# A change to a kernel

A Trainium2 kernel in Tile. Each change is traced through the code before it is run; then its result is given, and at the end why.

## The inputs

From the reference program:

~~~python
D_MODEL = 1024
BATCH = 1
SEQ = 256
DEPTH = 2
N_MIXERS = 2
N_A_LAYERS = (DEPTH + 1) // 2
N_B_LAYERS = DEPTH // 2
CHUNK = 128
GATE_WIDTH = D_MODEL
GATE_GROUPS = 8
GATE_GROUP_DIM = GATE_WIDTH // GATE_GROUPS
WINDOW_DILATIONS = ((128, 1), (512, 4), (2048, 16))
N_DIL_GROUPS = len(WINDOW_DILATIONS)
ATT_HEADS = 8
HEAD_DIM = 64
ATT_WIDTH = ATT_HEADS * HEAD_DIM
N_BUCKETS = 32
MAX_EXACT = N_BUCKETS // 2
REL_MAX_DISTANCE = max(w for w, _ in WINDOW_DILATIONS)
D_FF = 4 * D_MODEL
EPS = 1e-6
NEG_INF = -1e30
CHUNK_2 = 64
POOL_WINDOWS = (2, 4, 8, 16)
N_POOL_GROUPS = len(POOL_WINDOWS)
POOL_GROUP_DIM = D_MODEL // N_POOL_GROUPS
CONV_WIDTH = 3
D_FF_2 = ((8 * D_MODEL // 3 + 255) // 256) * 256
N_SUB = 3
N_MOD = 3
RMS_EPS = 1e-6
N_POOL_LAYERS = (DEPTH + 1) // 2
N_CONV_LAYERS = DEPTH // 2
_drawn_inputs = setup_inputs
def setup_inputs(seed=0):
    out = dict(first_inputs(seed))
    for name, value in second_inputs(seed + 1).items():
        if name != "x":
            out[name + "_2"] = value
    return out
def setup_inputs(seed=0):
    import zlib
    import numpy as np
    out = dict(_drawn_inputs(seed))
    spreads = {}
    factors = {'a_ln_b': 4.474}
    for name, (base, spread) in spreads.items():
        noise = np.random.default_rng([zlib.crc32(name.encode()), seed]).standard_normal(out[name].shape)
        drawn = base * np.exp(spread * noise) if base else spread * noise
        out[name] = __import__('jax').numpy.asarray(drawn.astype(out[name].dtype))
    for name, factor in factors.items():
        out[name] = (out[name] * factor).astype(out[name].dtype)
    return out
~~~

## The kernel

This version passes the check below. Parts that the changes do not touch are left out, as marked.

~~~python
import math
from contextlib import ExitStack
import numpy as np
import concourse.bass as bass
import concourse.tile as tile
from concourse import mybir
from concourse.masks import make_identity
from concourse._compat import with_exitstack
F32 = mybir.dt.float32
F32R = mybir.dt.float32r
AF = mybir.ActivationFunctionType
ALU = mybir.AluOpType
AX = mybir.AxisListType
PSUM = bass.MemoryType.PSUM
P = 128
T = 256
D = 1024
KD = D // P
EPS = 1e-6
NEG = -1e30
# ... lines 21 to 42 stand in the diff
        for kind, j in self.events:
            if kind == "h":
                o += [(up, l * self.n + u) for u in range(self.head)]
            elif kind == "u":
                o.append((up, l * self.n + j))
            elif kind in "dr":
                while got * 2 < (j + 1) * self.per:
# ... lines 50 to 52 left out
MLP = Plan(16, 2, 2, 3, 3)
GLU = Plan(22, 1, 2, 3, 6)
# ... lines 55 to 57 left out
def two_blocks(ctx: ExitStack, tc: tile.TileContext, a, out):
    nc = tc.nc
    V, S, G, PE = nc.vector, nc.scalar, nc.gpsimd, nc.tensor
    keep = ctx.enter_context(tc.tile_pool(name="keep", bufs=1))
    wraw = ctx.enter_context(tc.tile_pool(name="wraw", bufs=RAW))
# ... lines 63 to 70 stand in the diff
    ps_w = ctx.enter_context(tc.tile_pool(name="ps_w", bufs=4, space=PSUM))
    dram = ctx.enter_context(tc.tile_pool(name="dram", bufs=1, space=bass.MemoryType.DRAM))
    def bank_a():
        return ps_a.tile([P, 512], F32, tag="acc", name="acc")
    def bank_w():
        return ps_w.tile([P, 512], F32, tag="wk", name="wk")
    def acc_banks():
        return [[bank_a() for _ in range(2)] for _ in range(2)]
    x = keep.tile([P, 2, D], F32, name="x")
    for t in range(2):
        nc.sync.dma_start(x[:, t, :], a["x"][t * P:(t + 1) * P, :])
    vecs = keep.tile([P, N_VEC, KD], F32, name="vecs")
# ... lines 83 to 94 stand in the diff
    S.activation(cond, vecs[:, V_C, :], AF.Silu)
    order = []
    def add(name, first, n):
        order.extend((name, first + u) for u in range(n))
    add("a_in", 0, 8)
    add("a_out", 0, 4)
    order.extend(MLP.order("w_up", "w_down", 0))
# ... lines 102 to 116 left out
    merged = []
# ... lines 118 to 126 left out
    st = {"load": 0, "done": 0, "used": 0, "split": 0, "live": 0}
    raws, ready, mods, ada_acc = {}, {}, {}, {}
    later = []
    def load_to(n):
        while st["load"] < min(n, len(merged)):
            i = st["load"]
            _, name, idx = merged[i]
            r = wraw.tile([P, UNIT], F32, tag="raw", name="raw")
            r = r[:, :a[name].shape[2]]
# ... lines 136 to 173 stand in the diff
            for h in range(2):
                n = r.shape[1] // 2
                hi = whi_p.tile([P, HALF], F32R, tag="whi", name="whi")[:, :n]
                lo = wlo_p.tile([P, HALF], F32R, tag="wlo", name="wlo")[:, :n]
                part = r[:, h * n:(h + 1) * n]
                S.activation(hi, part, AF.Copy)
                V.tensor_tensor(lo, part, hi.bitcast(F32), op=ALU.subtract)
                w.append((hi, lo))
            ready[st["split"]] = w
            st["split"] += 1
            st["live"] += 2
            return
        v, part = divmod(idx, 4)
        if part == 0:
            acc = adap.tile([P, D], F32, tag="acc", name="ada_acc")
            G.memset(acc, 0.0)
            S.dma_start(acc[0:1, :], a["ada_b"][v:v + 1, :])
            ada_acc[v] = acc
        acc = ada_acc[v]
        for k in range(2):
            c = part * 2 + k
# ... lines 195 to 201 stand in the diff
        while st["split"] <= u or (st["split"] < min(u + 1 + ahead, len(order)) and st["live"] + 2 <= HALVES):
            load_to(st["done"] + RAW)
            process(st["done"])
            st["done"] += 1
        assert st["live"] <= HALVES
        st["used"] += 1
        return ready.pop(u)
    def used(halves=2):
        st["live"] -= halves
    load_to(RAW)
    def spread(ap):
# ... lines 213 to 226 stand in the diff
        G.tensor_tensor(y, ms, mhalf, op=ALU.pow)
        z = sm.tile([P, 1], F32, tag="z", name="z")
        V.scalar_tensor_tensor(z, y, ms, y, op0=ALU.mult, op1=ALU.mult)
        V.tensor_scalar(z, z, -0.5, 1.5, op0=ALU.mult, op1=ALU.add)
# ... lines 231 to 288 stand in the diff
        return hi[:, at:at + 256], lo[:, at:at + 256]
    def up_unit(w, bank=bank_w):
        b = bank()
        for c in range(2):
            ps = b[:, c * T:(c + 1) * T]
            cs = slice(c * P, (c + 1) * P)
            for k in range(KD):
                hi, lo = cols(w, k)
                PE.matmul(ps, lhsT=hi[:, cs], rhs=hT_hi[:, k, :], start=(k == 0), stop=False)
                PE.matmul(ps, lhsT=hi[:, cs], rhs=hT_lo[:, k, :], start=False, stop=False)
                PE.matmul(ps, lhsT=lo[:, cs], rhs=hT_hi[:, k, :], start=False, stop=(k == KD - 1))
        used()
        return b
    class Head:
        def __init__(self, pool, name, first, n):
            self.pool, self.n = pool, n
# ... lines 305 to 313 stand in the diff
                if u % 2 == 0:
                    out_.append(bank_a())
                o = out_[-1][:, (u % 2) * 256:(u % 2 + 1) * 256]
                ks = slice(t * P, (t + 1) * P)
                for k in range(KD):
                    hi, lo = cols(w, k)
                    PE.matmul(o, lhsT=hT_hi[:, k, ks], rhs=hi, start=(k == 0), stop=False)
                    PE.matmul(o, lhsT=hT_hi[:, k, ks], rhs=lo, start=False, stop=False)
# ... lines 322 to 328 stand in the diff
                for i, b in enumerate(self.tiles[t]):
# ... lines 330 to 343 stand in the diff
            for n, o in enumerate(outs):
                PE.matmul(o, lhsT=hi, rhs=w[wi][:, n * width:(n + 1) * width], start=(start and wi == 0), stop=False)
        for n, o in enumerate(outs):
            PE.matmul(o, lhsT=lo, rhs=w[0][:, n * width:(n + 1) * width], start=False, stop=stop)
    def down(acc, items, first, last):
        n_i = len(items)
        for t in range(2):
            for n in range(2):
                cs = slice(n * 512, (n + 1) * 512)
                for i, (lhs, w) in enumerate(items):
# ... lines 354 to 375 stand in the diff
        def items(c):
            out_ = []
            for lhs in parts.pop(c):
                i = len_done[0]
                len_done[0] += 1
                if i // 2 not in dn_w:
                    dn_w[i // 2] = weights(dn, l * plan.n_dn + i // 2)
                out_.append((lhs, dn_w[i // 2][i % 2]))
            return out_
        len_done = [0]
        rest = []
        for kind, j in plan.events:
            if kind == "h":
                head = Head(pool, up, l * plan.n, plan.head)
# ... lines 390 to 407 stand in the diff
        V.memset(rb[32:33, :], NEG)
        S.dma_start(rb[0:32, :], a["rel_bias"])
        oh = pr.tile([33, 3, LINE], F32, name="oh")
        S.dma_start(oh, a["onehot"])
        for g in range(3):
            b = bank_w()
            PE.matmul(b[:8, :LINE], lhsT=rb[:, g * 8:(g + 1) * 8], rhs=oh[:, g, :], start=True, stop=True)
            ln = pr.tile([8, LINE], F32, tag="ln", name="ln")
            V.tensor_copy(ln, b[:8, :LINE])
            S.dma_start(line[g * 8:(g + 1) * 8, :], ln)
    with tc.tile_pool(name="mixa", bufs=1) as pa, tc.tile_pool(name="mixa2", bufs=2) as pa2:
# ... lines 419 to 429 stand in the diff
                    k = u * 2 + i
                    ks = slice(t * P, (t + 1) * P)
# ... lines 432 to 438 stand in the diff
            for n in range(2):
                S.activation(v[:, t, n * 512:(n + 1) * 512], acc[t][n], AF.Gelu, accum_out=s2[:, n:n + 1])
            mu = sm.tile([P, 1], F32, tag="mu", name="mu")
            V.tensor_scalar(mu, s2[:, 0:1], s2[:, 1:2], 1.0 / D, op0=ALU.add, op1=ALU.mult)
            V.tensor_scalar(v[:, t, :], v[:, t, :], mu, None, op0=ALU.subtract)
            r = rstd(v[:, t, :])
            scaled(v[:, t, :], v[:, t, :], r)
# ... lines 446 to 451 left out
        acc = acc_banks()
        bs3 = bs.rearrange("p (g t) -> p g t", g=KD)
        for c in range(KD):
            b = bank_w()
            for t in range(2):
                PE.matmul(b[:, t * P:(t + 1) * P], lhsT=v[:, t, c * P:(c + 1) * P], rhs=wsT[:, c, :], start=True, stop=True)
            g = pa2.tile([P, T], F32, tag="g", name="g")
            for t in range(2):
                V.tensor_tensor(g[:, t * P:(t + 1) * P], b[:, t * P:(t + 1) * P], bs3[:, c, :], op=ALU.add)
            V.tensor_tensor(g, g, uT[:, c, :], op=ALU.mult)
            split3(hT_hi[:, c, :], hT_lo[:, c, :], g)
        w = [z for u in range(4) for z in weights("a_out", u)]
# ... lines 464 to 472 stand in the diff
                V.tensor_tensor(r, r, r, op=ALU.mult)
                hi = pf.tile([P, 512], F32R, tag="hi", name="hi")
# ... lines 475 to 488 stand in the diff
                S.activation(v[:, t, 2 * i:2 * i + n, 0:256], b[:, :n * 256].rearrange("p (g c) -> p g c", g=n), AF.Copy)
        def v_pair(i):
            o = [bank_a() for _ in range(2)]
            for u in range(2):
                w = weights("qkv_v2", i * 2 + u)
                for k in range(u * 4, u * 4 + 4):
                    hi, lo = w[(k % 4) // 2]
                    cs = slice((k % 2) * 384, (k % 2 + 1) * 384)
# ... lines 497 to 500 left out
            at = 256 + i * P
            for t in range(2):
                S.activation(v[:, t, :, at:at + P], o[t][:, :384].rearrange("p (g c) -> p g c", g=3), AF.Copy)
        o_hi = pb.tile([P, 4, T], F32R, name="o_hi")
        o_lo = pb.tile([P, 4, T], F32R, name="o_lo")
        bias_t, qk, prob = {}, {}, {}
        def load_bias(h):
            t_ = bc.tile([P, 3, T], F32, tag="bc", name="bias")
# ... lines 509 to 511 left out
            bias_t[h] = t_
        def project(i):
            b = up_unit(weights("qkv_qk", i), bank_a)
            z = pb2.tile([P, 2, T], F32, tag="qk", name="qk", bufs=6)
# ... lines 516 to 521 stand in the diff
            bias = bias_t.pop(h)
            r0 = slice((h % 2) * 64, (h % 2) * 64 + 64)
            z = [qk[h // 2 * 3 + g] for g in range(3)]
            prob[h] = []
            for t in range(2):
                nk = (t + 1) * P
# ... lines 528 to 534 stand in the diff
                        PE.matmul(b[:, g * P:(g + 1) * P], lhsT=z[g][r0, 0, 0:P], rhs=z[g][r0, 1, 0:P], start=True, stop=True)
                    V.scalar_tensor_tensor(L, b[:, :384].rearrange("p (g k) -> p g k", g=3), 0.125, bias[:, :, P:T], op0=ALU.mult, op1=ALU.add)
                else:
                    for g in range(2):
                        PE.matmul(b[:, g * T:(g + 1) * T], lhsT=z[g][r0, 0, P:T], rhs=z[g][r0, 1, :], start=True, stop=True)
                    b2 = bank_w()
                    PE.matmul(b2[:, :T], lhsT=z[2][r0, 0, P:T], rhs=z[2][r0, 1, :], start=True, stop=True)
# ... lines 542 to 546 left out
                den = sm.tile([P, 1], F32, tag="den", name="den")
                S.activation(Lf, Lf, AF.Exp, bias=mx, scale=1.0, accum_out=den)
                V.reciprocal(den, den)
                V.tensor_scalar(Lf, Lf, den, None, op0=ALU.mult)
                prob[h].append(L)
        def values(h, oT):
# ... lines 553 to 572 stand in the diff
        w, items = [], []
        for hp in range(4):
            scores(2 * hp)
            scores(2 * hp + 1)
            if hp < 3:
                for i in range(3):
                    project(hp * 3 + 3 + i)
            if hp == 1:
                v_pair(0)
            elif hp == 3:
                v_pair(1)
                w = [z for u in range(2) for z in weights("b_out", u)]
                acc = acc_banks()
                items = [((o_hi[:, c, :], o_lo[:, c, :]), w[c]) for c in range(4)]
                down(acc, items[0:1], True, False)
# ... lines 588 to 609 stand in the diff
                S.activation(s, b[:, 0:T], AF.Silu)
                V.tensor_tensor(s, b[:, T:2 * T], s, op=ALU.mult)
                hi = pf.tile([P, T], F32R, tag="hi", name="hi")
# ... lines 613 to 621 stand in the diff
        acc = []
        def work(t):
            if t == 0:
# ... lines 625 to 630 stand in the diff
                    sh, nx = 1 << i, levels[g][i]
                    at = max(lo_, sh)
                    V.tensor_tensor(nx[:, :, at:hi_], cur[:, :, at:hi_], cur[:, :, at - sh:hi_ - sh], op=ALU.add)
                    if t == 0:
                        S.activation(nx[:, :, :sh], cur[:, :, :sh], AF.Copy)
                    cur = nx
                m = pf.tile([P, 2, P], F32, tag="m", name="m")
                V.scalar_tensor_tensor(m, cur[:, :, lo_:hi_], 1.0 / (2 << g), src[:, :, lo_:hi_], op0=ALU.mult, op1=ALU.subtract)
                if t == 0:
                    n = 16
                    V.tensor_tensor(m[:, :, :n], cur[:, :, :n], inv[:, g:g + 1, :].to_broadcast([P, 2, n]), op=ALU.mult)
                    V.tensor_tensor(m[:, :, :n], m[:, :, :n], src[:, :, :n], op=ALU.subtract)
                hi = pf.tile([P, 2, P], F32R, tag="mhi", name="mhi")
                lo = pf.tile([P, 2, P], F32R, tag="mlo", name="mlo")
                split3(hi, lo, m)
                o = acc[t][g // 2][:, (g % 2) * T:(g % 2 + 1) * T]
                for i in range(2):
# ... lines 648 to 665 stand in the diff
            bw.extend([b[:, 0:T], b[:, T:2 * T]])
            while len(bw) >= 3:
                c = len(parts)
                cg, vv, bg = bw[:3]
                del bw[:3]
                cs = pf.tile([P, T], F32, tag="cs", name="cs")
                S.activation(cs, cg, AF.Copy)
                uu = pf.tile([P, T], F32, tag="uu", name="uu")
                V.tensor_tensor(uu, vv, cs, op=ALU.mult)
                cv = pf.tile([P, T], F32, tag="cv", name="cv")
                V.tensor_scalar(cv, uu, vecs[:, V_CONV + 2, c:c + 1], None, op0=ALU.mult)
                V.scalar_tensor_tensor(cv[:, 1:], uu[:, :T - 1], vecs[:, V_CONV + 1, c:c + 1], cv[:, 1:], op0=ALU.mult, op1=ALU.add)
                V.scalar_tensor_tensor(cv[:, 2:], uu[:, :T - 2], vecs[:, V_CONV, c:c + 1], cv[:, 2:], op0=ALU.mult, op1=ALU.add)
                V.tensor_tensor(cv, bg, cv, op=ALU.mult)
                hi = pf.tile([P, T], F32R, tag="chi", name="chi", bufs=KD)
# ... lines 681 to 726 stand in the diff
    return min(31, 16 + int(math.log(max(d, 1) / 16) / math.log(2048 / 16) * 16))
def _onehot():
    oh = np.zeros((33, 3, LINE), np.float32)
    for g, (window, dil) in enumerate(WINDOW_DILATIONS):
# ... lines 731 to 737 left out
def _inv_cnt():
    pos = np.arange(1, 17, dtype=np.float32)
    return np.concatenate([np.float32(1.0) / np.minimum(pos, np.float32(w)) for w in (2, 4, 8, 16)])[None, :]
def _pack(i):
    def cols(w):
        n = w.shape[1] // 256
        return w.reshape(KD, P, n, 256).transpose(2, 1, 0, 3).reshape(n, P, UNIT)
    def rws(w):
# ... lines 746 to 753 stand in the diff
    o["ln_b"] = i["a_ln_b"].reshape(1, D)
    o["b_s"] = i["a_b_s"].reshape(1, D)
    o["w_s"] = i["a_w_s"][0].transpose(2, 0, 1)
# ... lines 757 to 798 left out
~~~

## The check

Each version is built for the chip and then run in the instruction-level simulator with its race detector on. The run must end, and the outputs must be finite and agree with the reference within bounds. A version can fail by a data race, a semaphore race, a deadlock, NaN or inf, wrong values, a read of memory that it has not written, or a refusal by the build. The simulator fills memory that was never written with NaN and refuses most reads of bytes that still belong to an earlier tile. Tile gives a tile its slot at its first write; tiles of one tag take their slots in the order in which the code first writes them, while other ready work may be reordered; a deadlock over slots is found when the kernel is built.

## Change 1, to the kernel above

~~~diff
--- before.py
+++ after.py
@@ -21,22 +21,26 @@
 UNIT = 2048
 HALF = 1024
 NF2 = 22
-V_MIX, V_MLP, V_N2, V_CONV, V_C, V_POOL = 0, 2, 4, 10, 13, 14
-N_VEC = 15
+V_CONV, V_C = 0, 3
+N_VEC = 4
 WINDOW_DILATIONS = ((128, 1), (512, 4), (2048, 16))
 LINE = 384
 class Plan:
     def __init__(self, n, per, lag, head, tail):
         self.n, self.per, self.head = n, per, head
         self.n_dn = n * per // 2
-        ev = [("h", 0), ("u", head), ("x", 0)]
+        ev = [("h", 0)]
         at = 0
-        for j in range(head + 1, n + lag):
-            if j < n:
-                ev.append(("u", j))
-            while at <= j - lag:
-                ev.append(("d" if at < n - tail else "r", at))
-                at += 1
+        for i in range(n - head):
+            ev.append(("u", head + i))
+            if i < head:
+                ev.append(("x", i))
+            goal = i if i < head else head + i - lag + 1
+            for _ in range(2):
+                if at < min(goal, n - tail):
+                    ev.append(("d", at))
+                    at += 1
+        ev += [("d" if c < n - tail else "r", c) for c in range(at, n)]
         self.events = ev
     def order(self, up, dn, l):
         o, got = [], 0
@@ -63,8 +67,8 @@
     whi_p = ctx.enter_context(tc.tile_pool(name="whi", bufs=HALVES))
     wlo_p = ctx.enter_context(tc.tile_pool(name="wlo", bufs=HALVES))
     adap = ctx.enter_context(tc.tile_pool(name="adap", bufs=2))
-    modp = ctx.enter_context(tc.tile_pool(name="modp", bufs=6))
-    bc = ctx.enter_context(tc.tile_pool(name="bc", bufs=2))
+    modp = ctx.enter_context(tc.tile_pool(name="modp", bufs=2))
+    bc = ctx.enter_context(tc.tile_pool(name="bc", bufs=3))
     sm = ctx.enter_context(tc.tile_pool(name="sm", bufs=4))
     nrm = ctx.enter_context(tc.tile_pool(name="nrm", bufs=1))
     ps_a = ctx.enter_context(tc.tile_pool(name="ps_a", bufs=4, space=PSUM))
@@ -83,12 +87,16 @@
     S.dma_start(vecs, a["vecs"])
     ident = keep.tile([P, P], F32, name="ident")
     make_identity(nc, ident)
-    ones = keep.tile([P, 1], F32, name="ones")
-    V.memset(ones, 1.0)
+    pick = keep.tile([P, KD, KD], F32R, name="pick")
+    pick32 = keep.tile([P, KD, KD], F32, name="pick32")
+    V.memset(pick32, 0.0)
+    for k in range(KD):
+        V.memset(pick32[:, k, k:k + 1], 1.0)
+    V.tensor_copy(pick, pick32)
     mhalf = keep.tile([P, 1], F32, name="mhalf")
     V.memset(mhalf, -0.5)
     warm = keep.tile([P, 1], F32, name="warm")
-    G.tensor_tensor(warm, ones, mhalf, op=ALU.pow)
+    G.tensor_tensor(warm, pick32[:, 0, 0:1], mhalf, op=ALU.pow)
     hT_hi = keep.tile([P, KD, T], F32R, name="hT_hi")
     hT_lo = keep.tile([P, KD, T], F32R, name="hT_lo")
     cond = keep.tile([P, KD], F32, name="cond")
@@ -136,38 +144,33 @@
             nc.sync.dma_start(r, a[name][idx])
             raws[i] = r
             st["load"] += 1
-    def finish_vec(v, acc):
+    def finish_vec(v, acc, hi, lo):
         l, j = divmod(v, 9)
         sub, kind = divmod(j, 3)
-        b = bank_w()
-        for k in range(KD):
-            PE.matmul(b[:, k:k + 1], lhsT=acc[:, k * P:(k + 1) * P], rhs=ones, start=True, stop=True)
-        m = modp.tile([P, KD], F32, tag=("shift", "scale", "gate")[kind], name="mod")
-        if kind == 0:
-            V.tensor_copy(m, b[:, :KD])
-        elif kind == 1:
-            V.scalar_tensor_tensor(m, b[:, :KD], 1.0, vecs[:, V_N2 + l * 3 + sub, :], op0=ALU.add, op1=ALU.mult)
+        b = bank_w()[:KD, :P]
+        for i, z in enumerate((hi, lo)):
+            for k in range(KD):
+                PE.matmul(b, lhsT=pick[:, k, :], rhs=z[:, k * P:(k + 1) * P], start=(i == 0 and k == 0), stop=(i == 1 and k == KD - 1))
+        used(1)
+        m = modp.tile([KD, P], F32, tag="mod", name="mod")
+        if kind == 1 or v == 5:
+            g = modp.tile([KD, P], F32, tag="g", name="g")
+            S.dma_start(g, a["norm_g"][l * 3 + sub] if kind == 1 else a["pool_scale"])
+            if kind == 1:
+                V.scalar_tensor_tensor(m, b, 1.0, g, op0=ALU.add, op1=ALU.mult)
+            else:
+                V.tensor_tensor(m, b, g, op=ALU.mult)
         else:
-            if l == 0 and sub == 1:
-                V.tensor_tensor(m, b[:, :KD], vecs[:, V_POOL, :], op=ALU.mult)
-            else:
-                V.tensor_scalar(m, b[:, :KD], 0.5 if sub != 1 else 1.0, None, op0=ALU.mult)
-            later.append(lambda: finish_gate(v, m))
-            return
-        mods[v] = m
-    def finish_gate(v, m):
-        b = bank_w()
-        PE.transpose(b[:KD, :P], m, ident)
-        row = modp.tile([KD, P], F32, tag="row", name="row", bufs=2)
-        V.tensor_copy(row, b[:KD, :P])
-        g = dram.tile([KD, P], F32, name=f"gate{v}")
-        S.dma_start(g, row)
-        mods[v] = g.rearrange("(o k) p -> o (k p)", o=1)
-    def process(i):
-        kind, name, idx = merged[i]
+            V.tensor_scalar(m, b, 0.5 if kind == 2 and sub != 1 else 1.0, None, op0=ALU.mult)
+        d = dram.tile([KD, P], F32, name=f"mod{v}")
+        S.dma_start(d, m)
+        mods[v] = d.rearrange("(o k) p -> o (k p)", o=1)
+    def flush():
         todo, later[:] = list(later), []
         for f in todo:
             f()
+    def process(i):
+        kind, name, idx = merged[i]
         r = raws.pop(i)
         if kind == "w":
             w = []
@@ -195,7 +198,11 @@
             V.scalar_tensor_tensor(acc, r[:, k * D:(k + 1) * D], cond[:, c:c + 1], acc, op0=ALU.mult, op1=ALU.add)
         if part == 3:
             acc = ada_acc.pop(v)
-            later.append(lambda: finish_vec(v, acc))
+            hi = whi_p.tile([P, HALF], F32R, tag="whi", name="whi")
+            lo = wlo_p.tile([P, HALF], F32R, tag="wlo", name="wlo")
+            st["live"] += 1
+            split3(hi, lo, acc)
+            later.append(lambda: finish_vec(v, acc, hi, lo))
     def weights(name, idx, ahead=AHEAD):
         u = st["used"]
         assert order[u] == (name, idx), (order[u], name, idx)
@@ -213,14 +220,18 @@
         t_ = bc.tile([P, D], F32, tag="bc", name="bc")
         nc.sync.dma_start(t_, ap.to_broadcast([P, D]))
         return t_
+    def of(name, i):
+        return lambda: spread(a[name][i:i + 1, :])
     def split3(hi, lo, val):
         S.activation(hi, val, AF.Copy)
         V.tensor_tensor(lo, val, hi.bitcast(F32), op=ALU.subtract)
-    def rstd(src):
+    def rstd(src, meanwhile=None):
         ss = sm.tile([P, 2], F32, tag="ss", name="ss")
         for n in range(2):
             sq = nrm.tile([P, 512], F32, tag="half", name="sq", bufs=2)
             S.activation(sq, src[:, n * 512:(n + 1) * 512], AF.Square, scale=1.0 / 32.0, accum_out=ss[:, n:n + 1])
+        if meanwhile:
+            meanwhile()
         ms = sm.tile([P, 1], F32, tag="ms", name="ms")
         V.tensor_scalar(ms, ss[:, 0:1], EPS, ss[:, 1:2], op0=ALU.add, op1=ALU.add)
         y = sm.tile([P, 1], F32, tag="y", name="y")
@@ -231,58 +242,70 @@
         return y, z
     def scaled(out, src, r):
         V.tensor_scalar(out, src, r[0], r[1], op0=ALU.mult, op1=ALU.mult)
-    def wide(ap):
-        return ap.unsqueeze(2).to_broadcast([P, 4, P])
     def tok(ap, t):
         return ap[:, t * P:(t + 1) * P]
     class Norm:
-        def __init__(self, finish, gain, shift=None):
-            self.finish, self.gain, self.shift, self.val = finish, gain, shift, None
-            self.xn = {}
-        def a(self, t):
-            self.finish(t)
-            if callable(self.gain):
-                self.gain, self.shift = self.gain()
-            r = rstd(x[:, t, :])
-            xn = nrm.tile([P, D], F32, tag="xn", name="xn")
+        def __init__(self, add, add_row, gain, shift=None):
+            self.add, self.val, self.xn = add, None, {}
+            self.of = (add_row, gain, shift)
+        def load(self):
+            self.row, self.gain, self.shift = (z() if z else None for z in self.of)
+        def a(self, t, acc):
+            self.add(t, acc, self.row)
+            xn = nrm.tile([P, D], F32, tag="xn", name="xn", bufs=2)
+            r = rstd(x[:, t, :], lambda: V.tensor_tensor(xn, x[:, t, :], self.gain, op=ALU.mult))
+            if self.shift is not None:
+                rr = sm.tile([P, 1], F32, tag="r", name="r")
+                V.tensor_tensor(rr, r[0], r[1], op=ALU.mult)
             for n in range(2):
-                scaled(xn[:, n * 512:(n + 1) * 512], x[:, t, n * 512:(n + 1) * 512], r)
+                cs = slice(n * 512, (n + 1) * 512)
+                if self.shift is None:
+                    scaled(xn[:, cs], xn[:, cs], r)
+                else:
+                    V.scalar_tensor_tensor(xn[:, cs], xn[:, cs], rr, self.shift[:, cs], op0=ALU.mult, op1=ALU.add)
             self.xn[t] = xn
         def b(self, t):
             xn = self.xn.pop(t)
             ts_ = slice(t * P, (t + 1) * P)
-            gain, shift = self.gain, self.shift
-            vals = []
             for q in range(2):
                 b = bank_w()
                 for k in range(4):
                     c = q * 4 + k
                     PE.transpose(b[:, k * P:(k + 1) * P], xn[:, c * P:(c + 1) * P], ident)
                 cs = slice(q * 4, q * 4 + 4)
+                b = b.rearrange("p (k t) -> p k t", k=4)
                 if self.val is None:
-                    val = nrm.tile([P, 4, P], F32, tag="half", name="val", bufs=2)
+                    split3(hT_hi[:, cs, ts_], hT_lo[:, cs, ts_], b)
                 else:
-                    val = self.val[:, cs, ts_]
-                if shift is not None and q == 1:
-                    for k in range(4):
-                        c = 4 + k
-                        S.activation(val[:, k, :], b[:, k * P:(k + 1) * P], AF.Identity, scale=gain[:, c:c + 1], bias=shift[:, c:c + 1])
-                else:
-                    V.tensor_tensor(val, b.rearrange("p (k t) -> p k t", k=4), wide(gain[:, cs]), op=ALU.mult)
-                    if shift is not None:
-                        V.tensor_tensor(val, val, wide(shift[:, cs]), op=ALU.add)
-                vals.append(val)
-            if self.val is None:
-                for q, val in enumerate(vals):
-                    cs = slice(q * 4, q * 4 + 4)
-                    split3(hT_hi[:, cs, ts_], hT_lo[:, cs, ts_], val)
+                    S.activation(self.val[:, cs, ts_], b, AF.Copy)
     def enter(norm, work):
-        norm.a(0)
+        parts = list(work(0))
+        for p in parts[:-1]:
+            p()
+        norm.b(1)
+        parts[-1]()
+        for p in work(1):
+            p()
+    def leave(acc, items, norm):
+        steps = [[], []]
+        n_i = len(items)
+        for t in range(2):
+            for n in range(2):
+                for i in range(n_i):
+                    steps[t].append((t, n, i))
+        def emit(todo):
+            for t, n, i in todo:
+                lhs, w = items[i]
+                cs = slice(n * 512, (n + 1) * 512)
+                rows([acc[t][n]], (tok(lhs[0], t), tok(lhs[1], t)), (w[0][:, cs], w[1][:, cs]), False, i == n_i - 1)
+        at = len(steps[1]) * 2 // 3
+        emit(steps[0])
+        norm.a(0, acc)
+        emit(steps[1][:at])
         norm.b(0)
-        norm.a(1)
-        work(0)
-        norm.b(1)
-        work(1)
+        emit(steps[1][at:])
+        norm.a(1, acc)
+        used(n_i)
     def cols(w, k):
         hi, lo = w[k // 4]
         at = (k % 4) * 256
@@ -305,9 +328,9 @@
             self.get = lambda u: weights(name, first + u, 0)
             self.w, self.tiles = [], []
         def mm(self, t):
-            o = None
             out_ = []
-            for u in range(self.n):
+            self.tiles.append(out_)
+            def unit(u):
                 if t == 0:
                     self.w.append(self.get(u))
                 w = self.w[u]
@@ -322,7 +345,8 @@
                     PE.matmul(o, lhsT=hT_lo[:, k, ks], rhs=hi, start=False, stop=(k == KD - 1))
                 if t == 1:
                     used()
-            self.tiles.append(out_)
+            for u in range(self.n):
+                yield lambda u=u: unit(u)
         def store(self):
             for t in range(2):
                 s = self.pool.tile([P, self.n * 256], F32, tag="head", name="head", bufs=2)
@@ -330,14 +354,13 @@
                     n = min(512, self.n * 256 - i * 512)
                     S.activation(s[:, i * 512:i * 512 + n], b[:, :n], AF.Copy)
                 self.tiles[t] = s
-        def banks(self):
-            for u in range(self.n):
-                b = bank_w()
-                for c in range(2):
-                    for t in range(2):
-                        at = c * T + t * P
-                        PE.transpose(b[:, at:at + P], self.tiles[t][:, u * 256 + c * P:u * 256 + (c + 1) * P], ident)
-                yield b
+        def bank(self, u):
+            b = bank_w()
+            for c in range(2):
+                for t in range(2):
+                    at = c * T + t * P
+                    PE.transpose(b[:, at:at + P], self.tiles[t][:, u * 256 + c * P:u * 256 + (c + 1) * P], ident)
+            return b
     def rows(outs, lhs, w, start, stop, width=512):
         hi, lo = lhs
         for wi in (0, 1):
@@ -354,22 +377,20 @@
                     rows([acc[t][n]], (tok(lhs[0], t), tok(lhs[1], t)), (w[0][:, cs], w[1][:, cs]),
                          first and i == 0, last and i == n_i - 1)
         used(n_i)
-    def add_x(t, accs):
+    def add_x(t, acc, row):
         for n in range(2):
             xs = x[:, t, n * 512:(n + 1) * 512]
-            V.tensor_tensor(xs, accs[n], xs, op=ALU.add)
-    def add_gated(t, accs, gate):
+            V.tensor_tensor(xs, acc[t][n], xs, op=ALU.add)
+    def add_gated(t, acc, gate):
         for n in range(2):
             cs = slice(n * 512, (n + 1) * 512)
             y = nrm.tile([P, 512], F32, tag="half", name="gy", bufs=2)
-            V.tensor_tensor(y, accs[n], gate[:, cs], op=ALU.mult)
+            V.tensor_tensor(y, acc[t][n], gate[:, cs], op=ALU.mult)
             V.tensor_tensor(x[:, t, cs], y, x[:, t, cs], op=ALU.add)
     def mirror(ap):
         p0, (step, _) = ap.ap
         return bass.AP(ap.tensor, ap.offset + step * (P - 1), [p0, (step * P, 2), (-step, P)])
-    def gain_of(v):
-        return vecs[:, v, :]
-    def ffn(plan, up, dn, l, act, norm, pool):
+    def ffn(plan, up, dn, l, act, norm, nxt, pool):
         acc = []
         parts, dn_w = {}, {}
         first = [True]
@@ -390,18 +411,18 @@
                 enter(norm, head.mm)
                 head.store()
                 acc = acc_banks()
+                nxt.load()
             elif kind == "x":
-                for u, b in enumerate(head.banks()):
-                    parts[u] = act(b)
+                parts[j] = act(head.bank(j))
             elif kind == "u":
                 parts[j] = act(up_unit(weights(up, l * plan.n + j)))
+                flush()
             elif kind == "d":
                 down(acc, items(j), first[0], False)
                 first[0] = False
             else:
                 rest += items(j)
-        down(acc, rest, False, True)
-        return acc
+        leave(acc, rest, nxt)
     line = dram.tile([24, LINE], F32, name="line")
     with tc.tile_pool(name="rel", bufs=1) as pr:
         rb = pr.tile([33, 24], F32, name="rb")
@@ -419,11 +440,17 @@
         wsT = pa.tile([P, KD, P], F32, name="wsT")
         S.dma_start(wsT, a["w_s"])
         G.affine_select(out=wsT, in_=wsT, pattern=[[0, KD], [1, P]], compare_op=ALU.is_ge, fill=0.0, base=0, channel_multiplier=-1)
-        lng, lnb, bs = (spread(a[n]) for n in ("ln_g", "ln_b", "b_s"))
+        norm = Norm(lambda t, acc, row: None, None, of("mix_norm_g", 0))
+        nxt = Norm(add_x, None, of("mlp_norm_g", 0))
+        norm.load()
+        lng, lnb = spread(a["ln_g"]), spread(a["ln_b"])
+        norm.a(0, None)
+        norm.b(0)
+        norm.a(1, None)
         acc = acc_banks()
         vw = []
         def gate_rows(t):
-            for u in range(4):
+            def unit(u):
                 if t == 0:
                     vw.append(weights("a_in", u))
                 for i in range(2):
@@ -432,7 +459,11 @@
                     rows(acc[t], (hT_hi[:, k, ks], hT_lo[:, k, ks]), vw[u][i], k == 0, k == KD - 1)
                 if t == 1:
                     used()
-        enter(Norm(lambda t: None, gain_of(V_MIX)), gate_rows)
+            for u in range(4):
+                yield lambda u=u: unit(u)
+        enter(norm, gate_rows)
+        bs = spread(a["b_s"])
+        nxt.load()
         v = pa.tile([P, 2, D], F32, name="v")
         for t in range(2):
             s2 = sm.tile([P, 2], F32, tag="s2", name="s2")
@@ -464,9 +495,9 @@
         items = [((hT_hi[:, c, :], hT_lo[:, c, :]), w[c]) for c in range(KD)]
         for c in range(4):
             down(acc, items[c:c + 1], c == 0, False)
-        down(acc, items[4:], False, True)
-    def mlp(l, norm):
-        with tc.tile_pool(name="mlp", bufs=3) as pf:
+        leave(acc, items[4:], nxt)
+    def mlp(l, norm, nxt):
+        with tc.tile_pool(name="mlp", bufs=4) as pf:
             def act(b):
                 r = pf.tile([P, 512], F32, tag="r", name="relu", bufs=2)
                 S.activation(r, b, AF.Relu)
@@ -475,14 +506,15 @@
                 lo = pf.tile([P, 512], F32R, tag="lo", name="lo")
                 split3(hi, lo, r)
                 return [(hi[:, i * T:(i + 1) * T], lo[:, i * T:(i + 1) * T]) for i in range(2)]
-            return ffn(MLP, "w_up", "w_down", l, act, norm, pf)
-    def adder(acc):
-        return lambda t: add_x(t, acc[t])
-    acc = mlp(0, Norm(adder(acc), gain_of(V_MLP)))
+            ffn(MLP, "w_up", "w_down", l, act, norm, nxt, pf)
+    norm, nxt = nxt, Norm(add_x, None, of("mix_norm_g", 1))
+    mlp(0, norm, nxt)
+    norm, nxt = nxt, Norm(add_x, None, of("mlp_norm_g", 1))
     with tc.tile_pool(name="att", bufs=1) as pb, tc.tile_pool(name="att2", bufs=2) as pb2:
         v = pb.tile([P, 2, 3, 512], F32, name="vv")
         head = Head(pb, "qkv_v", 0, 3)
-        enter(Norm(adder(acc), gain_of(V_MIX + 1)), head.mm)
+        enter(norm, head.mm)
+        nxt.load()
         for t in range(2):
             for i, b in enumerate(head.tiles[t]):
                 n = 2 if i == 0 else 1
@@ -516,6 +548,7 @@
             S.activation(mirror(z[:, 0, :]), b[:, 0:T].rearrange("p (h t) -> p h t", h=2), AF.Copy)
             S.activation(z[:, 1, :], b[:, T:2 * T], AF.Copy)
             qk[i] = z
+            flush()
         def scores(h):
             if h < 7:
                 load_bias(h + 1)
@@ -528,7 +561,7 @@
                 if t == 0:
                     L = nrm.tile([P, 3, nk], F32, tag="half", name="L0", bufs=2)
                 else:
-                    L = pb2.tile([P, 3, nk], F32, tag="L1", name="L1")
+                    L = nrm.tile([P, 3, nk], F32, tag="xn", name="L1", bufs=2)
                 b = bank_w()
                 if t == 0:
                     for g in range(3):
@@ -553,20 +586,23 @@
             r0 = slice((h % 2) * 64, (h % 2) * 64 + 64)
             p0, p1 = prob.pop(h)
             pT = []
+            def product(g):
+                hs = slice(h * 64, (h + 1) * 64)
+                PE.matmul(oT[r0, 0:T], lhsT=v[:, 0, g, hs], rhs=pT[g][:, 0:T], start=(g == 0), stop=False)
+                PE.matmul(oT[r0, P:T], lhsT=v[:, 1, g, hs], rhs=pT[g][:, T:384], start=False, stop=(g == 2))
             for g in range(3):
                 b = bank_w()
                 PE.transpose(b[:, 0:P], p0[:, g, :], ident)
                 PE.transpose(b[:, P:2 * P], p1[:, g, 0:P], ident)
                 PE.transpose(b[:, 2 * P:3 * P], p1[:, g, P:T], ident)
-                pT.append(pb2.tile([P, 384], F32, tag="pT", name="pT", bufs=3))
+                pT.append(pb2.tile([P, 384], F32, tag="pT", name="pT", bufs=2))
                 if g == 1:
                     V.tensor_copy(pT[g], b[:, :384])
                 else:
                     S.activation(pT[g], b[:, :384], AF.Copy)
-            for g in range(3):
-                PE.matmul(oT[r0, 0:T], lhsT=v[:, 0, g, h * 64:(h + 1) * 64], rhs=pT[g][:, 0:T], start=(g == 0), stop=False)
-            for g in range(3):
-                PE.matmul(oT[r0, P:T], lhsT=v[:, 1, g, h * 64:(h + 1) * 64], rhs=pT[g][:, T:384], start=False, stop=(g == 2))
+                if g:
+                    product(g - 1)
+            product(2)
         load_bias(0)
         for i in range(3):
             project(i)
@@ -588,22 +624,38 @@
             oT = bank_w()
             for hh in range(2):
                 values(2 * hp + hh, oT)
-            of = nrm.tile([P, T], F32, tag="half", name="of", bufs=2)
-            S.activation(mirror(of), oT[:, :T].rearrange("p (h t) -> p h t", h=2), AF.Copy)
-            split3(o_hi[:, hp, :], o_lo[:, hp, :], of)
-        down(acc, items[1:], False, True)
-    acc = mlp(1, Norm(adder(acc), gain_of(V_MLP + 1)))
-    def mod_of(l, sub):
-        v = l * 9 + sub * 3
-        return lambda: (mods[v + 1], mods[v])
-    def gated(acc, v):
-        gate = []
-        def f(t):
-            if t == 0:
-                gate.append(spread(mods[v]))
-            add_gated(t, acc[t], gate[0])
-        return f
-    def swiglu(l, i, norm):
+            ot = nrm.tile([P, T], F32, tag="half", name="ot", bufs=2)
+            S.activation(mirror(ot), oT[:, :T].rearrange("p (h t) -> p h t", h=2), AF.Copy)
+            split3(o_hi[:, hp, :], o_lo[:, hp, :], ot)
+        leave(acc, items[1:], nxt)
+    def mod(l, sub, kind):
+        return lambda: spread(mods[l * 9 + sub * 3 + kind])
+    def mod_norm(l, sub, add, row):
+        return Norm(add, row, mod(l, sub, 1), mod(l, sub, 0))
+    def join(t, acc, fin):
+        add_x(t, acc, None)
+        xn = nrm.tile([P, D], F32, tag="xn", name="xn", bufs=2)
+        r = rstd(x[:, t, :], lambda: V.tensor_tensor(xn, x[:, t, :], fin, op=ALU.mult))
+        for n in range(2):
+            cs = slice(n * 512, (n + 1) * 512)
+            scaled(x[:, t, cs], xn[:, cs], r)
+    class Final:
+        def load(self):
+            self.gate, self.fin = mod(1, 2, 2)(), spread(a["final_g"])
+        def a(self, t, acc):
+            add_gated(t, acc, self.gate)
+            xn = nrm.tile([P, D], F32, tag="xn", name="xn", bufs=2)
+            r = rstd(x[:, t, :], lambda: V.tensor_tensor(xn, x[:, t, :], self.fin, op=ALU.mult))
+            for n in range(2):
+                cs = slice(n * 512, (n + 1) * 512)
+                scaled(xn[:, cs], xn[:, cs], r)
+                nc.sync.dma_start(out[t * P:(t + 1) * P, cs], xn[:, cs])
+        def b(self, t):
+            pass
+    norm, nxt = nxt, mod_norm(0, 0, join, of("final_norm_g", 0))
+    mlp(1, norm, nxt)
+    norm = nxt
+    def swiglu(l, i, norm, nxt):
         with tc.tile_pool(name="glu", bufs=6) as pf:
             def act(b):
                 s = pf.tile([P, T], F32, tag="s", name="silu", bufs=2)
@@ -613,9 +665,9 @@
                 lo = pf.tile([P, T], F32R, tag="lo", name="lo")
                 split3(hi, lo, s)
                 return [(hi, lo)]
-            return ffn(GLU, "ffn_in", "ffn_out", l * 2 + i, act, norm, pf)
-    def pool_mixer(norm, pf, inv):
-        norm.val = pf.tile([P, KD, T], F32, tag="val", name="val", bufs=1)
+            ffn(GLU, "ffn_in", "ffn_out", l * 2 + i, act, norm, nxt, pf)
+    def pool_mixer(norm, nxt, pf):
+        nxt.load()
         hT = norm.val
         w = weights("pool_w", 0)
         levels = [[pf.tile([P, 2, T], F32, tag=f"win{g}{i}", name="win", bufs=1) for i in range(g + 1)] for g in range(4)]
@@ -625,6 +677,8 @@
                 acc.extend(acc_banks())
             lo_, hi_ = t * P, (t + 1) * P
             for g in range(4):
+                if t == 0 and g == 2:
+                    norm.b(1)
                 src = hT[:, 2 * g:2 * g + 2, :]
                 cur = src
                 for i in range(g + 1):
@@ -648,18 +702,17 @@
                     j = g * 2 + i
                     at = (j % 4) * T
                     rows([o], (hi[:, i, :], lo[:, i, :]), tuple(z[:, at:at + T] for z in w[j // 4]), i == 0, i == 1, width=T)
-        norm.a(0)
-        norm.b(0)
-        norm.a(1)
-        norm.b(1)
         work(0)
+        nxt.a(0, acc)
         work(1)
+        nxt.b(0)
+        nxt.a(1, acc)
         used()
-        return acc
-    def conv_mixer(norm, pf):
+    def conv_mixer(norm, nxt, pf):
         head = Head(pf, "conv_in", 0, 3)
         enter(norm, head.mm)
         head.store()
+        nxt.load()
         bw, parts = [], []
         acc = acc_banks()
         def step(b):
@@ -681,46 +734,34 @@
                 lo = pf.tile([P, T], F32R, tag="clo", name="clo", bufs=KD)
                 split3(hi, lo, cv)
                 parts.append((hi, lo))
-        nxt = up_unit(weights("conv_in", 3))
-        for b in head.banks():
+        ahead = [up_unit(weights("conv_in", 3))]
+        for u in range(3):
+            step(head.bank(u))
+            if u < 2:
+                ahead.append(up_unit(weights("conv_in", 4 + u)))
+        for b in ahead:
             step(b)
-        step(nxt)
-        for u in range(4, 12):
+        for u in range(6, 12):
             step(up_unit(weights("conv_in", u)))
         w = [z for u in range(4) for z in weights("conv_out", u)]
         items = [(parts[c], w[c]) for c in range(KD)]
         for c in range(4):
             down(acc, items[c:c + 1], c == 0, False)
-        down(acc, items[4:], False, True)
-        return acc
-    fin1 = spread(a["final_norm_g"])
-    prev = acc
-    def join(t):
-        add_x(t, prev[t])
-        r = rstd(x[:, t, :])
-        scaled(x[:, t, :], x[:, t, :], r)
-        V.tensor_tensor(x[:, t, :], x[:, t, :], fin1, op=ALU.mult)
+        leave(acc, items[4:], nxt)
     inv = keep.tile([P, 4, 16], F32, name="inv")
     S.dma_start(inv, a["inv_cnt"].to_broadcast([P, 64]).rearrange("p (g t) -> p g t", g=4))
-    finish = join
     for l in range(2):
-        acc = swiglu(l, 0, Norm(finish, mod_of(l, 0)))
-        finish = gated(acc, l * 9 + 2)
-        with tc.tile_pool(name="mix2", bufs=2) as pf:
-            norm = Norm(finish, mod_of(l, 1))
-            acc = pool_mixer(norm, pf, inv) if l == 0 else conv_mixer(norm, pf)
-        finish = gated(acc, l * 9 + 5)
-        acc = swiglu(l, 1, Norm(finish, mod_of(l, 2)))
-        finish = gated(acc, l * 9 + 8)
-    fin2 = spread(a["final_g"])
-    for t in range(2):
-        finish(t)
-        r = rstd(x[:, t, :])
-        for n in range(2):
-            cs = slice(n * 512, (n + 1) * 512)
-            scaled(x[:, t, cs], x[:, t, cs], r)
-            V.tensor_tensor(x[:, t, cs], x[:, t, cs], fin2[:, cs], op=ALU.mult)
-            nc.sync.dma_start(out[t * P:(t + 1) * P, cs], x[:, t, cs])
+        with tc.tile_pool(name="mixv", bufs=1) as pv:
+            nxt = mod_norm(l, 1, add_gated, mod(l, 0, 2))
+            if l == 0:
+                nxt.val = pv.tile([P, KD, T], F32, name="val")
+            swiglu(l, 0, norm, nxt)
+            norm, nxt = nxt, mod_norm(l, 2, add_gated, mod(l, 1, 2))
+            with tc.tile_pool(name="mix2", bufs=2) as pf:
+                (pool_mixer if l == 0 else conv_mixer)(norm, nxt, pf)
+        norm, nxt = nxt, mod_norm(1, 0, add_gated, mod(0, 2, 2)) if l == 0 else Final()
+        swiglu(l, 1, norm, nxt)
+        norm = nxt
 def _bucket(d):
     if d < 16:
         return d
@@ -746,8 +787,11 @@
         n = w.shape[0] // 256
         return w.reshape(n, 2, P, D).transpose(0, 2, 1, 3).reshape(n, P, UNIT)
     o = {"x": i["x"].reshape(T, D)}
-    v = np.concatenate([i["mix_norm_g"], i["mlp_norm_g"], i["norm_g_2"].reshape(6, D), i["conv_w_2"].reshape(3, D), i["c_2"].reshape(1, D), i["pool_scale_2"].reshape(1, D)])
+    v = np.concatenate([i["conv_w_2"].reshape(3, D), i["c_2"].reshape(1, D)])
     o["vecs"] = v.reshape(N_VEC, KD, P).transpose(2, 0, 1)
+    o["mix_norm_g"], o["mlp_norm_g"] = i["mix_norm_g"], i["mlp_norm_g"]
+    o["norm_g"] = i["norm_g_2"].reshape(6, KD, P)
+    o["pool_scale"] = i["pool_scale_2"].reshape(KD, P)
     o["final_norm_g"] = i["final_norm_g"].reshape(1, D)
     o["final_g"] = i["final_g_2"].reshape(1, D)
     o["ln_g"] = i["a_ln_g"].reshape(1, D)
~~~

### Trace

1. The hunks, in order.
- Constants: `vecs` shrinks to 4 rows. `Plan` emits one `"x"` event per head unit and at most two `"d"` events per up unit.
- Pools: `modp` 6→2, `bc` 2→3.
- `ones` is replaced by `pick` (F32R) and `pick32`.
- `finish_vec`: a 16-matmul group into `bank_w()[:KD, :P]`, result stored to DRAM `mod{v}`. The deferred queue moves from `process` to `flush`.
- Ada end: `acc` is split into one `whi`/`wlo` pair, `live += 1`.
- `rstd` gains `meanwhile`. `Norm` loads rows through tag `bc`; `xn` gets 2 slots. `split3` reads PSUM. New `enter` and `leave`.
- `Head.mm` becomes a generator; `bank(u)`.
- `ffn`: `nxt.load()`, `flush()`, `leave`.
- Mixer A: explicit norm calls, later `bs`.
- `mlp` pool 3→4 slots.
- Attention: `L1` moves to tag `xn`, `pT` 3→2 slots, products interleaved, `of` renamed `ot`.
- `join`, `Final`, `pool_mixer`, `conv_mixer`, main loop with pool `mixv`; `_pack`.

2. `Plan` for MLP (16, 2, 2, 3, 3). i=0: u3, x0, goal 0. i=1: u4, x1, d0. i=2: u5, x2, d1. i=3: u6, goal 5, d2, d3. i=4: u7, goal 6, d4, d5. i=5: u8, d6. i=12: u15, goal capped at 13. Then r13 to r15.
Tag `hi` has 4 slots, written in order p3, p0, p4, p1, p5, p2, p6, p7, p8. p5 takes p0's slot (d0 precedes u5), p2 takes p1's (d1 follows x2 in the event list).
That needs a recount. Live at u5: p3, p4, p1 plus p5, which is 4. At x2, p2 is the fifth while p3, p4, p1, p5 are unread: d1 comes after x2.
The split of p2 waits for d1's matmuls. In PE program order d1 follows x2's transposes only, and those need a `bank_w`, not the slot. d1 needs p1, `acc` and its down weights. Tile may reorder ready work, so d1 can go first. A strict cycle does not exist in the data dependencies. The same overshoot by one occurs at u6 (p3, p4, p5, p2 live): here p6 waits for a release by d2, which follows it. d2 needs only p2 and weights. `whi` slots for those weights are bounded by `live`, and u6's own weights are freed by its matmuls. This closes on reordering, with some residual risk.

3. GLU (22, 1, 2, 3, 6), 6 slots: written p3, p0, p4, p1, (d0), p5, p2, (d1), p6: live 3, 4, 5, 2, 6 is 5. The tail holds p16 to p21, which is 6, with d15 issued at i=14. It fits.

4. PSUM `acc` tag, 4 banks. `enter` with a head of 3 uses 2 banks per t, 4 in all, allocated after `leave` read the previous four: `norm.a(0, acc)` frees two, `norm.a(1, acc)` the others. `head.store()` precedes the new `acc_banks()`. In `pool_mixer`, `acc[0]` banks are first written in `work(0)`, after `leave` of the swiglu. No bank is requested while all four wait on later code.

5. Tag `bc`, 3 slots. Mixer A: gain, `lng`, `lnb` fill it; `bs` takes the gain's slot after `norm.a(1)`. `nxt.load()` is a fourth, waiting until `lng` is read in the layer norm, which depends on `a_in` units 0 to 3 already issued. This DMA sits on the sync queue with weight loads, but nothing before the layer norm needs a later load. In attention, the `mlp_norm_g` row stays live plus two biases: 3. `mod_norm` loads row, gain, shift: 3, after the previous three were read in `norm.a(1)`. `load_bias(h + 1)` in `scores(2hp+1)`: bias h−1 is already read. Closed by the count.

6. Tag `xn`, 2 slots, now shared with `L1` ([P, 3, 256], 3 KiB, within 4 KiB). `norm.b(0)` in `leave` and `norm.b(1)` in `enter` free both before `scores`. Two heads give two `L1`, read by `values` in the same `hp` trip. In `join`, one `xn` is written and fully read before the `xn` of `Norm.a`; at t=1 `norm.b(0)` has freed slot 0. `meanwhile` writes all of `xn` before `scaled` reads it.

7. `oT` accumulation. Order: g0 start into `oT[r0, 0:T]`, then columns P:T without start, then g1, g2. The Trainium skill, in "PSUM — Partial Sum Buffer", states that a start clears the bits of the bank on the quadrants written and that writes set them. The first matmul covers 0:256, so everything later adds. Interleaved transposes take other `wk` banks: `oT` is live, three remain. `pT[2]` needs `pT[0]`'s slot, released by `product(0)`, emitted in trip g=1. Sound.

8. `finish_vec`. `pick[p, k, j]` is 1 when j = k, so row k of `b` receives the partition sum of `z[:, kP:(k+1)P]`; the first matmul starts all 8×128 outputs. Both operands are F32R, `pick` written by a V copy. `norm_g` is [6, KD, P] and `pool_scale` [KD, P], matching `g`. v=5 is l=0, sub=1, kind=2, as before. The row `(k p)` is feature order, matching token-major `xn`.

9. `mods` availability. `flush` now runs only after `u` events and `project`. `mods[0]`, `mods[1]` are needed at the head of `mlp(1)`, and l=1 vectors later; `pool_mixer` loads 5, 6, 7 at its start. The merge of ada units, lines 102 to 126, is left out. Formerly vectors were needed at about the same boundary, and now one FFN earlier. A missing key would refuse the build. Also `live` holds 1 until a flush; the assert against `HALVES` cannot be evaluated, its value being left out.

10. `pool_mixer`. `norm.b(0)` in `leave` wrote `val[:, :, 0:P]`; `work(0)` reads columns below 128 only; `norm.b(1)` at g=2 fills the rest before `work(1)`. `inv` is now a closure name, defined before the call. `nxt.b(0)` writes `hT_hi`, which this mixer does not read.

11. `leave` and `hT_hi` in mixer A: `norm.b(0)` overwrites token columns 0:128 while the remaining `steps[1]` read columns 128:256. Disjoint. `norm.b(1)` follows in the next `enter`.

12. Name `of`: the local in attention is renamed, so `of("final_norm_g", 0)` calls the function. In `conv_mixer`, three `ahead` banks plus one head bank make 4: b3; x0, b4; x1, b5; x2 finds b3, b4, b5 and half-consumed x1 (x0 halves and x1's first half form c=0; x1's second half stays in `bw`). x2 would be a fifth bank if x1 is live. After step x0 `bw` has 2; after x1, 4−3 = 1, x0 freed. Live: b3, b4, x1; b5 is allocated next, making 4. x2 needs a fifth. x1's second half is `cg` of the next triple, read only inside `step(x2)` by `S.activation(cs, cg, AF.Copy)`, which needs x1 alone, not x2. That copy can be scheduled first, releasing x1. `cs` has 2 slots. No cycle.

13. Space: `bc` +4 KiB, `xn` +4 KiB, `mlp` +4 KiB, against `L1` and `pT` savings; the total cannot be formed.

14. No fault is certain. Possible ones: a missing `mods` key or space (H), a slot deadlock (D). The riskiest access is x2's bank in `conv_mixer`, closed by the `cs` copy. A pass is forecast.

Verdict before the run: it passes the check (chance of passing: 62 in 100).

### Result

The version passed the check.

## Why change 1 passed

A near version deadlocked:

~~~text
DeadlockException: Deadlock detected!
Tile g_6818 (needed by I-6819, InstDMACopy from kernel.py::158) is waiting for a slot of tag 'g' (without tag= or offset=, a tile's tag is its name) of pool 'modp' (bufs=2); all of that tag's slots are held by g_3777, g_5125.
Tile bias_3597 (needed by I-3598, InstDMACopy from kernel.py::543) is waiting for a slot of tag 'bc' of pool 'bc' (bufs=3); all of that tag's slots are held by bc_3004, bias_3290, bias_3567.
Tile pT_3531 (needed by I-3532, InstActivation from kernel.py::598) is waiting for a slot of tag 'pT' (without tag= or offset=, a tile's tag is its name) of pool 'att2' (bufs=2); all of that tag's slots are held by pT_3519, pT_3525.
[cut]
~~~

From that version to this one:

~~~diff
--- before.py
+++ after.py
@@ -587,4 +587,8 @@
             p0, p1 = prob.pop(h)
             pT = []
+            def product(g):
+                hs = slice(h * 64, (h + 1) * 64)
+                PE.matmul(oT[r0, 0:T], lhsT=v[:, 0, g, hs], rhs=pT[g][:, 0:T], start=(g == 0), stop=False)
+                PE.matmul(oT[r0, P:T], lhsT=v[:, 1, g, hs], rhs=pT[g][:, T:384], start=False, stop=(g == 2))
             for g in range(3):
                 b = bank_w()
@@ -597,8 +601,7 @@
                 else:
                     S.activation(pT[g], b[:, :384], AF.Copy)
-            for g in range(3):
-                PE.matmul(oT[r0, 0:T], lhsT=v[:, 0, g, h * 64:(h + 1) * 64], rhs=pT[g][:, 0:T], start=(g == 0), stop=False)
-            for g in range(3):
-                PE.matmul(oT[r0, P:T], lhsT=v[:, 1, g, h * 64:(h + 1) * 64], rhs=pT[g][:, T:384], start=False, stop=(g == 2))
+                if g:
+                    product(g - 1)
+            product(2)
         load_bias(0)
         for i in range(3):
~~~

The weakest place was `values`, where the change cut tag `pT` from `bufs=3` to `bufs=2`. The message shows the rule that a tile waits while all slots of its tag are held; Tile frees a slot only after the last access to its tile.

In the near version every `g` ran `oT[r0, 0:T]` before any `oT[r0, P:T]`. The last read of `pT[0]`, `pT[g][:, T:384]` at g=0, stood behind the g=2 matmul into the overlapping `oT[r0, 0:T]`, which needs `pT[2]`, which needs the slot of `pT[0]`. The message shows pT_3531, needed by I-3532 (the InstActivation of line 598, which is `S.activation(pT[g], b[:, :384], AF.Copy)`, here for the third `pT` tile in a row, g=2), waiting on pT_3519 and pT_3525. The waits on `bc` and `g` are likely downstream. The kernel before the change had the same matmul order, protected by `bufs=3`.

The line `if g: product(g - 1)` closes it: `product(0)` makes both reads of `pT[0]` in trip g=1, before `pT[2]` is written. The new order keeps the sum: the g=0 matmul with `start` writes columns 0:256, so every later write adds, as the Trainium skill states in "PSUM — Partial Sum Buffer". A run on a chip: not run.

The trace in hindsight. Step 7 decided it. Step 2 holds: with `goal = i`, d0 stands at i=1, and tag `hi` is one tile over its 4 slots at x2 and at u6. Step 12 is false in "three `ahead` banks plus one head bank make 4" as the peak: five are live at x2, as it then found. Step 3 holds. The pass settles the slot doubts of steps 2 and 12 for the build, the `mods` keys and `HALVES` assert of step 9, and the space of step 13. Steps 9 and 13 rested on left-out lines; steps 2 and 12 rested on reordering of ready work.

To carry over. When a change lowers `bufs` of a tag below the number of tiles a loop writes, check that the last reader of the oldest tile does not depend on the tile that needs its slot, including through ordered matmuls into one PSUM region.
